# A change to a kernel

A Trainium2 kernel in raw Bass. Each change is traced through the code before it is run; then its result is given, and at the end why.

## The inputs

From the reference program:

~~~python
D_MODEL = 1024
BATCH = 1
SEQ = 256
DEPTH = 2
GRID_W = 64
CTX_LEN = 256
RMS_EPS = 1e-6
ROPE_BASE = 10000.0
FNET_GROUPS = 4
FNET_GROUP_DIM = 64
FNET_WIDTH = FNET_GROUPS * FNET_GROUP_DIM
NA_HEADS = 12
NA_HEAD_DIM = 64
NA_WIDTH = NA_HEADS * NA_HEAD_DIM
NA_KH = 8
NA_KW = 16
NA_KEYW = 2 * NA_KW
NA_NCB = GRID_W // NA_KW
AB_IN = FNET_WIDTH + 3 * NA_WIDTH
AB_OUT = FNET_WIDTH + NA_WIDTH
RET_HEADS = 4
RET_DK = D_MODEL // RET_HEADS
RET_DV = 2 * RET_DK
RET_QK = RET_HEADS * RET_DK
RET_V = RET_HEADS * RET_DV
RET_IN = 2 * RET_QK + 2 * RET_V
RET_CHUNK = 128
N_EXPERTS = 16
N_GROUPS = 4
EXPERTS_PER_GROUP = N_EXPERTS // N_GROUPS
TOP_K = 2
D_EXPERT = D_MODEL // 2
DEPTH_2 = 1
EPS = 1e-6
ATTN_GROUPS = ((128, 1), (512, 4), (2048, 16))
N_GROUPS_2 = 3
HEADS_PER_GROUP = 8
HEAD_DIM = 64
ATTN_WIDTH = HEADS_PER_GROUP * HEAD_DIM
N_ATTN_HEADS = N_GROUPS_2 * HEADS_PER_GROUP
ATTN_QKV_COLS = N_GROUPS_2 * 3 * ATTN_WIDTH
NUM_BUCKETS = 32
REL_MAX_DISTANCE = 1024
def setup_inputs(seed=0):
    out = dict(first_inputs(seed))
    for name, value in second_inputs(seed + 1).items():
        if name != "x":
            out[name + "_2"] = value
    return out
def setup_inputs(seed=0):
    import zlib
    import numpy as np
    out = dict(_drawn_inputs(seed))
    spreads = {}
    factors = {'na_rpb': 8.0,
     'norm_w_2': 3.946,
     'q_norm_w_2': 8.0,
     'k_norm_w_2': 8.0,
     'rel_bias_2': 3.478,
     'lb_fwd_2': 3.077,
     'lb_bwd_2': 3.207,
     'hg_norm_w_2': 8.0}
    for name, (base, spread) in spreads.items():
        noise = np.random.default_rng([zlib.crc32(name.encode()), seed]).standard_normal(out[name].shape)
        drawn = base * np.exp(spread * noise) if base else spread * noise
        out[name] = jnp.asarray(drawn.astype(out[name].dtype))
    for name, factor in factors.items():
        out[name] = (out[name] * factor).astype(out[name].dtype)
    return out
~~~

## The kernel

This version passes the check below. Parts that the changes do not touch are left out, as marked.

~~~python
from contextlib import ExitStack
import numpy as np
import concourse.bass as bass
from concourse import mybir
F32 = mybir.dt.float32
BF16 = mybir.dt.bfloat16
F32R = mybir.dt.float32r
I32 = mybir.dt.int32
U32 = mybir.dt.uint32
ALU = mybir.AluOpType
ACT = mybir.ActivationFunctionType
AX = mybir.AxisListType
P = 128
D = 1024
KT = D // P
SEQ = 256
T = 2 * SEQ
CTX, LAT = slice(0, SEQ), slice(SEQ, T)
SLOTS = 3
BLK = 4096
# ... lines 21 to 30 left out
EXPERTS = 16
AT_H = 8
# ... lines 33 to 35 left out
HG = 8
CH = 32
# ... lines 38 to 43 left out
B_MIXO = B_ADA1 + 4
# ... lines 45 to 49 left out
B_RETO = B_ADA4 + 8
B_MOE1 = B_RETO + 4
B_IB = B_MOE1 + 48
# ... lines 53 to 61 stand in the diff
    for name, n in parts:
        out[name] = slice(at, at + n)
        at += n
    return out, at
# ... lines 66 to 135 left out
def build(nc, w_all, h0, smalls, rpb, cst_d, ca_d, cb_d, cc_d, sel_d, toep_d, xtok_d, y_d, out_d):
    ctx = ExitStack()
    with ctx:
        def sb(name, cols):
            return ctx.enter_context(nc.sbuf_tensor(name, [P, cols], F32))
        def sem(name):
            return ctx.enter_context(nc.semaphore(name))
        ps = ctx.enter_context(nc.psum_tensor("ps", [P, 8, 512], F32))
# ... lines 144 to 150 stand in the diff
        XT_lo = ctx.enter_context(nc.sbuf_tensor("XT_lo", [P, KT * T], F32R))[:, :].rearrange("p (k t) -> p k t", k=KT)
        cst = sb("cst", CST_N)
        sm = sb("sm", SM_N)
        c2s = sb("c2s", 2 * KT + 32)
        modc = sb("modc", 2 * 96)[:, :].rearrange("p (l m s) -> p l m s", l=2, s=2)
        gains = sb("gains", 4 * 2 * KT)[:, :].rearrange("p (n m s) -> p n m s", n=4, s=2)
        inv_rms = sb("inv_rms", T)
        tiny = sb("tiny", 64)
        eps_col = tiny[:, 32:33]
        tick = ctx.enter_context(nc.sbuf_tensor("tick", [P, 32], mybir.dt.bfloat16))
# ... lines 161 to 166 stand in the diff
                      for n in ("w_hi", "w_lo"))
        x_hi, x_lo = (ctx.enter_context(nc.sbuf_tensor(n, [P, 2 * D], F32R))[:, :].rearrange("p (b k s) -> p b k s", b=2, k=KT)
                      for n in ("x_hi", "x_lo"))
        last_part = sb("last_part", 30400 - 16064 - 2 * BLK - 2 * 2 * D)
        def area(at, cols):
            assert at + cols <= 30400
            return arena[:, at:at + cols]
        def area_r(at, cols):
            assert at + cols <= 30400
            return arena_r[:, at:at + cols]
# ... lines 177 to 180 left out
        def as_f32(rounded):
            return rounded.bitcast(F32)
# ... lines 183 to 221 left out
        gR = area(14336, 4096).rearrange("p (m t) -> p m t", m=16)
# ... lines 223 to 236 left out
        q_b, g_b, zgA, zgB = z1[:, 2], z1[:, 3], z1[:, 4], z1[:, 5]
# ... lines 238 to 256 left out
        z2 = area(14336, 7168).rearrange("p (m t) -> p m t", m=28)
# ... lines 258 to 273 left out
        w_full = [sem(f"w_full{j}") for j in range(SLOTS)]
        w_free = [sem(f"w_free{j}") for j in range(SLOTS)]
        c2_ready, mod_ready, tick_ready = sem("c2_ready"), sem("mod_ready"), sem("tick_ready")
        nm_sq, nm_ms, nm_std, nm_tmp, nm_x = map(sem, ("nm_sq", "nm_ms", "nm_std", "nm_tmp", "nm_x"))
        nm_lo, dw_hi, dw_lo, dw_used = map(sem, ("nm_lo", "dw_hi", "dw_lo", "dw_used"))
        res_done = sem("res_done")
        dve_step = sem("dve_step")
        mx_mm, mx_ev = sem("mx_mm"), sem("mx_ev")
        fn_mm, fn_ev = sem("fn_mm"), sem("fn_ev")
        bias_ready = sem("bias_ready")
        sx_s, sx_neg, sx_e, sx_p, sx_t, sx_c, sx_o, sx_ev = map(sem, (
            "sx_s", "sx_neg", "sx_e", "sx_p", "sx_t", "sx_c", "sx_o", "sx_ev"))
        MIX_UNITS = 22
        rt_mm, rt_sig, gate_ready, gT_mm, gT_ev, gb_mm, gb_ev = map(sem, (
            "rt_mm", "rt_sig", "gate_ready", "gT_mm", "gT_ev", "gb_mm", "gb_ev"))
        up1, up3, silu_rdy, gated_rdy, hid_rdy, dn_mm, dn_free = map(sem, (
            "up1", "up3", "silu_rdy", "gated_rdy", "hid_rdy", "dn_mm", "dn_free"))
        xt_mm, xt_ev, x_st, sel_rdy, pos_mm, full_rdy, slots_rdy, ix_mm, ix_rdy = map(sem, (
            "xt_mm", "xt_ev", "x_st", "sel_rdy", "pos_mm", "full_rdy", "slots_rdy", "ix_mm", "ix_rdy"))
        f_x, f_xa, f_xd, f_u1, f_u3, f_s, f_h, f_ht, f_he, f_d, f_ya, f_hh, f_cmb, f_cT = map(sem, (
            "f_x", "f_xa", "f_xd", "f_u1", "f_u3", "f_s", "f_h", "f_ht", "f_he", "f_d", "f_ya", "f_hh", "f_cmb", "f_cT"))
        f_c = sem("f_c")
        hi_rdy, lo_rdy, split_used, mr_mm, mr_ev, mt_mm, mt_ev = map(sem, (
            "hi_rdy", "lo_rdy", "split_used", "mr_mm", "mr_ev", "mt_mm", "mt_ev"))
        xg_ld, y_st = ([[sem(f"{n}{i}{j}") for j in range(2)] for i in range(2)] for n in ("xg_ld", "y_st"))
        c_ld = [sem(f"c_ld{i}") for i in range(2)]
# ... lines 300 to 306 stand in the diff
            "lv_rdy", "gs_mm", "pt_rdy", "ho_mm", "ho_ev", "go_rdy", "hn_mm", "hn_std", "hb_mm", "hg_done"))
        lb_e, lb_s, tz_mm, tz_rdy, tz_st = map(sem, ("lb_e", "lb_s", "tz_mm", "tz_rdy", "tz_st"))
        z2_mm, z2_ev, v2_mm, v2_ev = map(sem, ("z2_mm", "z2_ev", "v2_mm", "v2_ev"))
        qn_mm, qn_std, qn_rcp, qn_bc, qn_done = map(sem, ("qn_mm", "qn_std", "qn_rcp", "qn_bc", "qn_done"))
        ya_mm, ya_ev, yb_mm, yb_ev, yo_mm, yo_ev, out_done = map(sem, (
            "ya_mm", "ya_ev", "yb_mm", "yb_ev", "yo_mm", "yo_ev", "out_done"))
# ... lines 313 to 320 stand in the diff
        AT_PAIRS = [(hp, q) for hp in range(AT_H // 2) for q in range(2)]
        AT0 = len(NA_PAIRS)
        def na_q(seg, q):
            return slice(seg * SEQ + q * P, seg * SEQ + (q + 1) * P)
        def half(h):
            return slice(HD * (h % 2), HD * (h % 2) + HD)
        def part_of(n, q, turned, of):
            s = of[:, (n % SLOTS) * BLK:(n % SLOTS + 1) * BLK]
            if turned:
                return s[:, q * 1024:(q + 1) * 1024].rearrange("p (k m) -> p k m", k=2)
            return s.rearrange("p (k m) -> p k m", k=KT)[:, :, q * P:(q + 1) * P]
        def mix_hi(p):
            return mix_w[p % 5].rearrange("p (k m) -> p k m", k=4 if 14 <= p < 16 else 2 if p >= 16 else KT)
        def mix_part(p, of):
            n = B_MIX + p // 4
            if 14 <= p < 16:
                s = of[:, (n % SLOTS) * BLK:(n % SLOTS + 1) * BLK].rearrange("p (k m) -> p k m", k=KT)
                return s[:, 4 * (p - 14):4 * (p - 14) + 4, SEQ:2 * SEQ]
            return part_of(n, p % 4, p >= 16, of)
        def mix_free(p):
# ... lines 341 to 346 stand in the diff
            return buf.rearrange("p (k m) -> p k m", k=2 if p // 4 in RET_V else KT)
        def ret_free(p):
            if p < 4 or p == 32:
                return None
            if p in (33, 34):
                return rp_mm, 32
# ... lines 353 to 358 left out
        def z_piece(p):
            if p < 8:
                return B_IB + p // 4, p % 4, True, area_r((18432 if p < 4 else 14336) + 1024 * (p % 4), 1024)
            if p < 56:
                at = 8192 + 1024 * (p % 4)
                if p >= 40 and p % 4 < 2 or p >= 48:
                    at = 24576 + 1024 * (p % 2)
# ... lines 366 to 400 left out
        def _(sp):
            sp.dma_start(sm[:, :], smalls).then_inc(ld_sm, 16)
            for j in range(SLOTS):
                sp.dma_start(slot(j), w_all[j]).then_inc(w_full[j], 16)
                if j == 0:
                    sp.dma_start(cst[:, :], cst_d).then_inc(ld_cst, 16)
                    sp.dma_start(hT, h0).then_inc(ld_h, 16)
            with sp.Fori(1, N_BLK // SLOTS) as i:
                for j in range(SLOTS):
                    sp.wait_ge(w_free[j], i)
                    sp.dma_start(slot(j), w_all[i * SLOTS + j]).then_inc(w_full[j], 16)
# ... lines 412 to 420 stand in the diff
                nt = 4 if layer == 0 else 2
                pool.wait_ge(ix_rdy, 2 * layer + 1)
                pool.wait_ge(x_st, 64 if layer == 0 else 96)
# ... lines 424 to 440 left out
            for layer in range(2):
                pool.wait_ge(res_done, 2 * layer + 1)
                by_load(pool, layer, gather, ungather)
                pool.wait_ge(res_done, 2 * layer + 2)
# ... lines 445 to 459 left out
        def _(pe):
            def arrive(n):
                pe.wait_ge(w_full[n % SLOTS], 16 * (n // SLOTS + 1))
            def chain(out, pairs):
                for i, (a, b) in enumerate(pairs):
                    last = nc.tensor.matmul(out, a, b, start=(i == 0), stop=(i == len(pairs) - 1))
                return last
            def release(n):
                nc.tensor.matmul(ps[0:32, 7, 0:2], tick[:, 0:32], tick[:, 0:2], start=True, stop=True).then_inc(
                    w_free[n % SLOTS], 1)
# ... lines 470 to 486 left out
            def mod_cols_of(a, bank, after=1):
# ... lines 488 to 490 left out
                at = 8 * (after - 1)
# ... lines 492 to 497 left out
            def three_terms(out, a_hi, a_lo, b_hi, b_lo, first, final):
                for i, (a, b) in enumerate(((a_hi, b_hi), (a_lo, b_hi), (a_hi, b_lo))):
                    last = nc.tensor.matmul(out, a, b, start=(first and i == 0), stop=(final and i == 2))
                return last
# ... lines 502 to 666 left out
            def experts(layer):
# ... lines 668 to 677 left out
                w2 = w[2].rearrange("p (k m) -> p k m", k=4)
# ... lines 679 to 709 left out
            for b in range(5):
                for m in range((4, 4, 4, 2, 0)[b]):
# ... lines 712 to 714 left out
                    w, w2 = mix_hi(unit), mix_part(unit, ring_r)
# ... lines 716 to 754 left out
            for i in range(len(NA_PAIRS) + 3):
                if i < len(NA_PAIRS):
                    seg, hp, q = NA_PAIRS[i]
# ... lines 758 to 767 left out
                    last.then_inc(sx_s, 1)
                if 0 <= i - 2 < len(NA_PAIRS):
# ... lines 770 to 772 left out
                    if u:
                        pe.wait_ge(sx_c, u)
# ... lines 775 to 779 left out
                    last.then_inc(sx_t, 1)
                if i >= 3:
                    u = i - 3
                    seg, hp, q = NA_PAIRS[u]
                    n = 4 if seg else 2
                    pe.wait_ge(sx_c, u + 1)
                    if u >= 2:
                        pe.wait_ge(sx_ev, u - 1)
                    for kt in range(n):
                        for e in range(2):
                            h = 2 * hp + e
                            last = nc.tensor.matmul(ps[half(e), 6 + u % 2, 0:P], Vt[:, kt, h * HD:(h + 1) * HD],
# ... lines 792 to 806 stand in the diff
            mod_rows_of(9, 5)
            mod_cols_of(8, 6)
            mod_cols_of(9, 6)
# ... lines 810 to 821 left out
            for b in range(12):
                n = B_RET + b
                for m in range(4):
                    if unit >= 4:
                        pe.wait_ge(rp_ev, unit - 3)
# ... lines 827 to 837 left out
                    else:
                        pe.wait_ge(dw_lo, DW_RET + unit + 1)
                        w, w2 = ret_hi(unit), part_of(n, m, False, ring_r)
# ... lines 841 to 861 left out
            for h in range(RET_H):
# ... lines 863 to 876 left out
                chain(ps[:, 4, 0:SEQ], [(ones, sqR[:, m]) for m in range(4)]).then_inc(rn_mm, 1)
# ... lines 878 to 881 left out
            for b in range(4):
                arrive(B_RETO + b)
                w = slot(B_RETO + b, "p (k m) -> p k m", k=16)
# ... lines 885 to 892 stand in the diff
            by_load(pe, 1, routed, dense)
            norm(4)
            norm(5)
            def z_tile(p, out, between=None):
                w, w2 = z_hi(p), z_part(p, ring_r)
                for k in range(KT):
                    last = three_terms(out, w[:, k], w2[:, k], z_x[:, k], XT_lo[:, k, LAT], k == 0, k == KT - 1)
# ... lines 900 to 904 left out
            for b in range(2):
                for tt in range(2):
                    for k in range(KT):
                        if b == 0 and tt == 0:
                            pe.wait_ge(nm_lo, LO_Z + k + 1)
                        if tt == 0 and k % 2 == 0:
                            pe.wait_ge(dw_lo, DW_Z + 4 * b + k // 2 + 1)
# ... lines 912 to 1001 left out
            for b in range(10):
                for hf in range(2):
# ... lines 1004 to 1006 left out
                    if b < 7:
                        for m in range(2):
                            if 1 <= 2 * u + m <= 4:
                                gla_spread(2 * u + m - 1)
                            elif 2 * u + m == 5:
                                pe.wait_ge(hg_done, 4)
                            pe.wait_ge(dw_lo, DW_Z + 56 + 2 * u + m + 1)
                            last = z_tile(56 + 2 * u + m, ps[:, u % 6, m * SEQ:(m + 1) * SEQ])
                        last.then_inc(z2_mm, 1)
                        if u >= 3:
                            sum_heads(u - 3)
                    else:
                        if u == 14:
                            sum_heads(11)
                        for k in range(KT):
# ... lines 1022 to 1024 left out
                            if hf == 0 and k % 2 == 0:
                                pe.wait_ge(dw_lo, DW_Z + 56 + p + 1)
                            last = z_rows(56 + p, k, hf, ps[:, u % 6, :])
                            if hf == 1 and k % 2 == 1 and k < KT - 1:
                                last.then_inc(dw_used, 1)
                        last.then_inc(z2_mm, 1)
# ... lines 1031 to 1036 stand in the diff
                    if i:
                        pe.wait_ge(sx_neg, AT0 + i)
                    for g in range(AT_G):
                        for e in range(2):
                            last = nc.tensor.matmul(ps[:, 2 * e + g // 2, (g % 2) * SEQ:(g % 2 + 1) * SEQ],
                                                    z2[half(e), 4 + 8 * g + hp, q * P:(q + 1) * P],
                                                    z2[half(e), 8 + 8 * g + hp, :], start=True, stop=True)
                    last.then_inc(sx_s, 1)
                if i >= 3:
                    u = i - 3
                    hp, q = AT_PAIRS[u]
                    pe.wait_ge(sx_c, AT0 + u + 1)
                    if u:
                        pe.wait_ge(sx_ev, AT0 + u)
# ... lines 1051 to 1057 left out
                    last.then_inc(sx_o, 1)
                if 0 <= i - 2 < len(AT_PAIRS):
                    u = i - 2
                    pe.wait_ge(sx_p, AT0 + u + 1)
                    for t in range(12):
# ... lines 1063 to 1095 stand in the diff
                a, b = NORM_COLS[i]
                if i == 0:
                    act.wait_ge(ld_h, 16)
                elif i < 5:
                    act.wait_ge(res_done, i)
                else:
                    act.wait_ge(nm_tmp, NORM_AT[5])
                for k in range(KT):
                    nc.scalar.activation(XT[:, k, a:b], hT[:, k, a:b], ACT.Square).then_inc(nm_sq, 1)
                act.wait_ge(nm_ms, i + 1)
                nc.scalar.activation(inv_rms[:, 0:b - a], ps[:, 7, 0:b - a], ACT.Sqrt, bias=eps_col, scale=1.0 / D).then_inc(nm_std, 1)
# ... lines 1107 to 1236 left out
            for u in range(22):
                act.wait_ge(mx_mm, u + 1)
# ... lines 1239 to 1252 left out
            for n, (seg, f) in enumerate((s, f) for s in range(2) for f in range(2)):
                act.wait_ge(fn_mm, 2 * n + 1)
                nc.scalar.activation(acs[:, 0], ps[:, 4, :].rearrange("p (t c) -> p t c", t=2), ACT.Copy).then_inc(fn_ev, 1)
# ... lines 1256 to 1261 stand in the diff
                    n2 = 2 * T if NA_PAIRS[u][0] else 2 * SEQ
                    act.wait_ge(sx_t, u + 1)
                    if u >= 2:
                        act.wait_ge(sx_o, u - 1)
                    nc.scalar.activation(probsT0[:, u % 2, 0:n2], ps[:, 4:6, :].rearrange("p b k -> p (b k)")[:, 0:n2],
                                         ACT.Copy).then_inc(sx_c, 1)
                if i < len(NA_PAIRS):
                    nk = T if NA_PAIRS[i][0] else SEQ
                    act.wait_ge(sx_neg, i + 1)
                    if i >= 2:
                        act.wait_ge(sx_t, i - 1)
                    for e in range(2):
                        last = nc.scalar.activation(probs0[:, i % 2, e, 0:nk], ps[:, 2 * (i % 2) + e, 0:nk], ACT.Exp,
# ... lines 1275 to 1280 stand in the diff
            norm_out(1)
            router(0)
            by_load(act, 0, routed, dense)
# ... lines 1284 to 1290 left out
            def ret_split(p):
                n = B_RET + p // 4
                if p % 4 == 0:
                    act.wait_ge(w_full[n % SLOTS], 16 * (n // SLOTS + 1))
                if ret_free(p):
                    act.wait_ge(*ret_free(p))
                nc.scalar.activation(ret_hi(p), part_of(n, p % 4, p // 4 in RET_V, ring), ACT.Copy).then_inc(dw_hi, 1)
# ... lines 1298 to 1345 left out
            def z_split(p):
                n, q, turned, buf = z_piece(p)
                if q == 0:
                    act.wait_ge(w_full[n % SLOTS], 16 * (n // SLOTS + 1))
                if z_free(p):
                    act.wait_ge(*z_free(p))
                nc.scalar.activation(z_hi(p), z_part(p, ring), ACT.Copy).then_inc(dw_hi, 1)
# ... lines 1353 to 1389 left out
            act.wait_ge(hn_mm, HG)
            nc.scalar.activation(r8, ps[0:HG, 6, 0:SEQ], ACT.Sqrt, bias=eps_col[0:HG], scale=1.0 / P).then_inc(hn_std, 1)
            for p in range(59, 61):
                z_split(p)
            for u in range(20):
                act.wait_ge(z2_mm, u + 1)
                src = ps[:, u % 6, :]
                if u < 2:
                    nc.scalar.activation(z2[:, 2 * u:2 * u + 2], src.rearrange("p (m t) -> p m t", m=2), ACT.Silu).then_inc(z2_ev, 1)
                elif u < 14:
                    nc.scalar.activation(z2[:, 2 * u:2 * u + 2], src.rearrange("p (m t) -> p m t", m=2), ACT.Copy)
                    if u >= 4:
                        act.wait_ge(qn_mm, u - 3)
                    nc.scalar.activation(sq2[:, u % 2], src, ACT.Square).then_inc(z2_ev, 1)
                else:
# ... lines 1405 to 1410 stand in the diff
                            z_split(p)
# ... lines 1412 to 1417 stand in the diff
                    if i >= 4:
                        act.wait_ge(sx_o, AT0 + i - 3)
                    nc.scalar.activation(probsT2, ps[:, 4:7, :].rearrange("p b k -> p (b k)"), ACT.Copy).then_inc(sx_c, 1)
                if i < len(AT_PAIRS):
                    act.wait_ge(sx_neg, AT0 + i + 1)
                    for e in range(2):
                        p2 = probs2[i % 3][:, e]
# ... lines 1425 to 1433 stand in the diff
            def link(ins):
                steps[0] += 1
                ins.then_inc(dve_step, 1)
                dve.wait_ge(dve_step, steps[0])
            def mods_out(a, bank, at=0):
                dve.wait_ge(mt_mm, 12 if a == 10 else a + 1)
                layer, m = a // 12, 4 * (a % 12)
                nc.vector.tensor_tensor(modc[:, layer, m:m + 4], ps[:, bank, at:at + 8].rearrange("p (m s) -> p m s", s=2),
                                        sm[:, SM["ada_b"]][:, 48 * layer + m:48 * layer + m + 4].unsqueeze(2).broadcast_to([P, 4, 2]),
                                        ALU.add).then_inc(mt_ev, 1)
# ... lines 1444 to 1515 left out
            def routed(layer):
# ... lines 1517 to 1524 left out
                at, val, top = rt2[:, 0:n16], rt2[:, 64:64 + n16], rt2[:, 128:128 + n16]
# ... lines 1526 to 1669 left out
            def mix_split(p):
                dve.wait_ge(dw_hi, p + 1)
                nc.vector.tensor_tensor(mix_part(p, ring_r), mix_part(p, ring), as_f32(mix_hi(p)), ALU.subtract).then_inc(dw_lo, 1)
            mix_split(0)
            dve.wait_ge(mod_ready, 1)
            for k in range(KT):
# ... lines 1676 to 1681 left out
                nc.vector.tensor_tensor(XT_lo[:, k], XT[:, k], as_f32(mix_x[:, k]), ALU.subtract).then_inc(nm_lo, 1)
# ... lines 1683 to 1686 left out
            for q in range(2):
# ... lines 1688 to 1690 left out
                bias_rdy = nc.vector.tensor_tensor(b, b, ca[:, CA["shut"]].unsqueeze(1).broadcast_to(shape), ALU.add)
                for p in (range(12, 16), range(16, 20))[q]:
                    mix_split(p)
# ... lines 1694 to 1699 stand in the diff
                    dve.wait_ge(sx_s, i + 1)
                    nc.vector.tensor_reduce(stat[:, 8 * i:8 * i + 2], ps[:, 2 * (i % 2):2 * (i % 2) + 2, 0:nk], AX.X, ALU.max,
                                            negate=True).then_inc(sx_neg, 1)
                if 0 <= i - 1 < len(NA_PAIRS):
                    u = i - 1
                    nk = T if NA_PAIRS[u][0] else SEQ
# ... lines 1706 to 1710 left out
                    last.then_inc(sx_p, 1)
                if i >= 3:
                    u = i - 3
# ... lines 1714 to 1720 stand in the diff
                    last = nc.vector.scalar_tensor_tensor(part, ps[:, m % 4, seg * SEQ:(seg + 1) * SEQ],
                                                          modc[:, 0, 16 + m, seg:seg + 1], part, ALU.mult, ALU.add)
                last.then_inc(mx_ev if m < 7 else res_done, 1)
# ... lines 1724 to 1726 left out
            def norm_lo(i, k, seg, n, hi):
# ... lines 1728 to 1731 left out
                nc.vector.tensor_tensor(XT_lo[:, k, seg * SEQ:(seg + 1) * SEQ], part, as_f32(hi[:, k]), ALU.subtract).then_inc(nm_lo, 1)
            def ret_split(p):
                n = B_RET + p // 4
                dve.wait_ge(dw_hi, DW_RET + p + 1)
                nc.vector.tensor_tensor(part_of(n, p % 4, p // 4 in RET_V, ring_r), part_of(n, p % 4, p // 4 in RET_V, ring),
                                        as_f32(ret_hi(p)), ALU.subtract).then_inc(dw_lo, 1)
# ... lines 1738 to 1742 left out
            for k in range(KT):
                nc.vector.tensor_tensor(XT[:, k, CTX], hT[:, k, CTX], inv_rms[:, CTX], ALU.mult).then_inc(nm_tmp, 1)
# ... lines 1745 to 1780 left out
            for h in range(RET_H):
                if h == 0:
                    dve.wait_ge(rp_mm, 48)
# ... lines 1784 to 1799 left out
                g = gR[:, 4 * h:4 * h + 4]
                link(nc.vector.tensor_tensor(g, g, irR.unsqueeze(1).broadcast_to([P, 4, SEQ]), ALU.mult))
                nc.vector.tensor_tensor(g, g, oR, ALU.mult).then_inc(rn_rdy, 1)
                for a in range(max(16, 15 + 2 * h), 17 + 2 * h):
# ... lines 1804 to 1812 stand in the diff
            def z_split(*ps_):
                for p in ps_:
                    dve.wait_ge(dw_hi, DW_Z + p + 1)
                    nc.vector.tensor_tensor(z_part(p, ring_r), z_part(p, ring), as_f32(z_hi(p)), ALU.subtract).then_inc(dw_lo, 1)
            norm(4)
            dve.wait_ge(nm_tmp, NORM_AT[5])
            z_split(*range(4))
            norm(5)
            for k in range(KT):
                dve.wait_ge(nm_x, NORM_AT[4] + k + 1)
                nc.vector.tensor_tensor(XT_lo[:, k, LAT], XT[:, k, LAT], as_f32(z_x[:, k]), ALU.subtract).then_inc(nm_lo, 1)
            z_split(*range(4, 12))
            def gla_decay(d):
                dve.wait_ge(z1_ev, 4 * (d + 1))
                for h in range(HG):
                    at = 8 * d + h
# ... lines 1829 to 1866 left out
            def gla_levels(d):
# ... lines 1868 to 1873 left out
                for n, x, first in ((L2K, bc, 2 * d), (L2Q, lf, 2 - 2 * d)):
                    of = x[:, d].rearrange("p h (j c t) -> p (h j) c t", j=2, t=CH)[:, :, first:first + 2]
# ... lines 1876 to 1912 left out
            for h in range(HG):
# ... lines 1914 to 1925 left out
                nc.vector.tensor_tensor(diag, diag, mrg.rearrange("p (k x) -> p k x", k=2), ALU.add).then_inc(pt_rdy, 1)
# ... lines 1927 to 1933 left out
            for i in range(HG // 2):
                dve.wait_ge(hb_mm, i + 1)
                g2 = g_b[:, 2 * i:2 * i + 2]
                nc.vector.tensor_tensor(g2, g2, ps[:, 6, :].rearrange("p (e t) -> p e t", e=2), ALU.mult).then_inc(hg_done, 1)
# ... lines 1938 to 1944 stand in the diff
                dve.wait_ge(qn_bc, v + 1)
                w = (tiny[:, 40:43] if v % 4 < 2 else sm[:, SM["kn"]])[:, v // 4:v // 4 + 1]
                z = z2[:, 4 + 2 * v:6 + 2 * v]
# ... lines 1948 to 1953 stand in the diff
                    dve.wait_ge(ld_bias2[i % 4], 32 * (i // 4 + 1))
                    if i >= 3:
                        dve.wait_ge(sx_t, AT0 + i - 2)
# ... lines 1957 to 1960 left out
                    last.then_inc(sx_neg, 1)
                if 0 <= i - 1 < len(AT_PAIRS):
                    u = i - 1
                    dve.wait_ge(sx_e, AT0 + u + 1)
# ... lines 1965 to 1969 left out
                if i >= 3:
                    u = i - 3
                    hp, q = AT_PAIRS[u]
# ... lines 1973 to 1986 stand in the diff
def columns_of(v):
    return np.ascontiguousarray(v.reshape(-1, P).T)
def weight_blocks(w, rows, cols):
    k, m = w.shape
    b = w.reshape(k // rows, rows // P, P, m // cols, cols)
    return b.transpose(0, 3, 2, 1, 4).reshape(-1, P, rows // P * cols)
def kernel(**inputs):
# ... lines 1994 to 1998 left out
    blocks = [ada[0], weight_blocks(a["mixab_w_in"][0], D, 512), ada[1], weight_blocks(a["mixab_w_out"][0], D, 512), ada[2]]
    def expert_blocks(layer):
        w1 = a["moe_w1"][layer].reshape(EXPERTS, KT, P, 512).transpose(0, 2, 1, 3).reshape(EXPERTS, P, BLK)
        w3 = a["moe_w3"][layer].reshape(EXPERTS, KT, P, 2, 256).transpose(0, 2, 3, 1, 4).reshape(EXPERTS, P, BLK)
        w2 = a["moe_w2"][layer].reshape(EXPERTS, 4, P, D).transpose(0, 2, 1, 3).reshape(EXPERTS, P, BLK)
# ... lines 2004 to 2007 left out
    qk = rw[:, :2048].reshape(D, 8, 2, 2, 64).transpose(0, 1, 3, 2, 4).reshape(D, 2048)
    blocks.append(weight_blocks(qk, D, 512))
    blocks.append(weight_blocks(rw[:, 2048:], D, 512))
    blocks.append(ada[4])
    blocks.append(weight_blocks(a["ret_w_out"][0], 2048, 256))
    blocks.append(expert_blocks(1))
# ... lines 2014 to 2021 stand in the diff
    rows = lambda v: np.broadcast_to(v.reshape(1, -1), (P, v.size))
    c2 = np.stack([columns_of(a["c_ctx"]), columns_of(a["c"][0])], -1).reshape(P, 2 * KT)
    rel = np.zeros((P, 24), a["rel_bias_2"].dtype)
# ... lines 2025 to 2037 left out
    args = {k: nc.dram_tensor(k, v.shape, F32, kind="ExternalInput").ap() for k, v in arrays.items()}
    args["toep_d"] = nc.dram_tensor("toep_d", (24, 512), F32, kind="Internal").ap()
    args["xtok_d"] = nc.dram_tensor("xtok_d", (T, D), F32, kind="Internal").ap()
    args["y_d"] = nc.dram_tensor("y_d", (EXPERTS * P, D), F32, kind="Internal").ap()
    args["out_d"] = nc.dram_tensor("out_d", (P, KT, SEQ), F32, kind="ExternalOutput").ap()
# ... lines 2043 to 2045 left out
~~~

## The check

Each version is built for the chip and then run in the instruction-level simulator with its race detector on. The run must end, and the outputs must be finite and agree with the reference within bounds. A version can fail by a data race, a semaphore race, a deadlock, NaN or inf, wrong values, a read of memory that it has not written, or a refusal by the build. The simulator fills memory that was never written with NaN and refuses most reads of bytes that still belong to an earlier tile. The race detector takes semaphore waits and drains, with what follows from them, as order. Queue order serves between TensorE's matmuls and transposes, except in the row-tile case below; on another engine it does not order a compute instruction's write after an earlier compute instruction's read, whatever the distance. It also counts as data races, when nothing orders them, two engines on one PSUM bank and 32-partition quadrant, reads included; two matmuls from different row tiles of one tiling mode into one bank and quadrant; and two Pool instructions in which different Q7 cores both read or both write the same 16 partitions, the cores being counted from each operand's start partition. A wait on an engine's compute instruction covers its earlier compute instructions. Most reads of SBUF or PSUM bytes last written under another tensor's name are refused, padding included.

## Change 1, to the kernel above

~~~diff
--- before.py
+++ after.py
@@ -53,9 +53,9 @@
 B_Z1 = B_IB + 2
 B_Z2 = B_Z1 + 12
 B_V2 = B_Z2 + 7
-B_PA = B_V2 + 3
-B_PB = B_PA + 1
-B_WO = B_PB + 2
+B_PB = B_V2 + 3
+B_PA = B_PB + 2
+B_WO = B_PA + 1
 N_BLK = B_WO + 2
 def columns(*parts):
     at, out = 0, {}
@@ -144,7 +144,10 @@
         with nc.sbuf_tensor("ring", [P, SLOTS * BLK], F32) as ring:
             pass
         ring_r = ctx.enter_context(nc.sbuf_tensor("ring_r", [P, SLOTS * BLK], F32R))
-        hT = sb("hT", KT * T)[:, :].rearrange("p (k t) -> p k t", k=KT)
+        with nc.sbuf_tensor("hT", [P, KT * T], F32) as hT_:
+            pass
+        hT = hT_[:, :].rearrange("p (k t) -> p k t", k=KT)
+        hT_r = ctx.enter_context(nc.sbuf_tensor("hT_r", [P, KT * T], F32R))[:, :].rearrange("p (k t) -> p k t", k=KT)
         with nc.sbuf_tensor("XT", [P, KT * T], F32) as XT_:
             pass
         XT = XT_[:, :].rearrange("p (k t) -> p k t", k=KT)
@@ -161,6 +164,8 @@
         with nc.sbuf_tensor("arena", [P, 30400], F32) as arena:
             pass
         with nc.sbuf_tensor("arena_r", [P, 30400], F32R) as arena_r:
+            pass
+        with nc.sbuf_tensor("below_lo", [P, 6144], F32), nc.sbuf_tensor("last_lo", [P, 4096], F32R) as last_lo:
             pass
         lower = ctx.enter_context(nc.sbuf_tensor("lower", [P, 16064], F32))
         w_hi, w_lo = (ctx.enter_context(nc.sbuf_tensor(n, [P, BLK], F32R))[:, :].rearrange("p (q c) -> p q c", q=4)
@@ -300,7 +305,7 @@
         rp_mm, rp_ev, rope_done, lg_ready, dk_arg, dk_exp, dk_rdy, rs_mm, rs_rdy, ro_mm, ro_ev, rn_mm, rn_std, rn_rdy = \
             map(sem, ("rp_mm", "rp_ev", "rope_done", "lg_ready", "dk_arg", "dk_exp", "dk_rdy", "rs_mm", "rs_rdy",
                       "ro_mm", "ro_ev", "rn_mm", "rn_std", "rn_rdy"))
-        y_mm, y_ev = sem("y_mm"), sem("y_ev")
+        xo_hi = sem("xo_hi")
         z1_mm, z1_ev, ib_mm, ib_ev = map(sem, ("z1_mm", "z1_ev", "ib_mm", "ib_ev"))
         f_rdy, lf_rdy, b_rdy, e_rdy = map(sem, ("f_rdy", "lf_rdy", "b_rdy", "e_rdy"))
         lv_rdy, gs_mm, pt_rdy, ho_mm, ho_ev, go_rdy, hn_mm, hn_std, hb_mm, hg_done = map(sem, (
@@ -313,8 +318,8 @@
         def slot(n, pattern=None, **kw):
             s = ring[:, (n % SLOTS) * BLK:(n % SLOTS + 1) * BLK]
             return s.rearrange(pattern, **kw) if pattern else s
-        DW_RET, DW_Z = 20, 20 + 48
-        LO_RET, LO_Z = KT, KT + 2 * KT
+        DW_MO, DW_RET, DW_Z, DW_LAST = 20, 28, 76, 76 + 96
+        LO_MO, LO_RET, LO_Z, LO_G, LO_AT, LO_ZG = 8, 16, 32, 40, 48, 52
         NORM_AT = [0, KT, 2 * KT, 4 * KT, 5 * KT, 6 * KT, 7 * KT]
         NORM_COLS = [(0, T), (0, T), (0, T), (SEQ, T), (SEQ, T), (SEQ, T)]
         NA_PAIRS = [(seg, hp, q) for seg in (1, 0) for hp in range(NA_H // 2) for q in range(2)]
@@ -341,6 +346,40 @@
             if p < 5:
                 return None
             return mx_mm, {19: 18}.get(p, p - 4)
+        mo_x = area_r(7168, 4096).rearrange("p (k t) -> p k t", k=KT)
+        mo_w = [area_r(at, 1024).rearrange("p (k m) -> p k m", k=KT) for at in (13312, 14336, 15360, 11264, 12288)]
+        def mixo_free(p):
+            if p < 3:
+                return None
+            return (sx_s, len(NA_PAIRS) // 2) if p < 5 else (mx_mm, MIX_UNITS + p - 4)
+        g_hi, g_lo = hT_r[:, :, CTX], last_lo[:, 0:2048].rearrange("p (k t) -> p k t", k=KT)
+        at_hi, at_lo = XT_lo[:, 0:4, CTX], XT_lo[:, 4:KT, CTX]
+        zg_hi, zg_lo = hT_r[:, :, CTX], last_lo[:, 2048:4096].rearrange("p (k t) -> p k t", k=KT)
+        def last_hi(p):
+            if p < 8 and p % 6 < 2:
+                return XT_lo[:, :, SEQ + p % 6 * P:SEQ + p % 6 * P + P]
+            at = 1024 * (p % 4 - 2) if p in (2, 3) else 1024 * (p - 2) if p < 6 else 1024 * (p % 4)
+            if 12 <= p < 16:
+                at = (12288, 26112, 27648, 4608)[p - 12]
+            return area_r(at, 1024).rearrange("p (k m) -> p k m", k=4 if 8 <= p < 12 else KT)
+        def last_part(p, of):
+            if p < 8:
+                return part_of(B_PB + p // 4, p % 4, False, of)
+            if p >= 12:
+                return part_of(B_WO + (p - 12) // 4, p % 4, False, of)
+            s = of[:, (B_PA % SLOTS) * BLK:(B_PA % SLOTS + 1) * BLK].rearrange("p (k m) -> p k m", k=4)
+            return s[:, :, (p - 8) * SEQ:(p - 7) * SEQ]
+        def last_free(p):
+            n = len(AT_PAIRS)
+            if p < 2:
+                return z2_mm, 20
+            if p < 6:
+                return sx_neg, AT0 + n
+            if p < 12:
+                return yb_mm, p - 5
+            if p < 16:
+                return (sx_o, AT0 + n) if p == 15 else (sx_t, AT0 + n)
+            return ya_mm, 2 * (p - 15)
         RET_V = range(4, 8)
         def ret_hi(p):
             buf = ret_w[p % 4 if p < 32 else 4 + (p - 32) % 3]
@@ -412,9 +451,10 @@
             for n in range(N_BLK - (N_BLK - SLOTS) % SLOTS, N_BLK):
                 sp.wait_ge(w_free[n % SLOTS], n // SLOTS)
                 sp.dma_start(slot(n), w_all[n]).then_inc(w_full[n % SLOTS], 16)
-            sp.wait_ge(yo_ev, KT)
-            sp.dma_start(out_d, XT[:, :, LAT]).then_inc(out_done, 16)
-            sp.wait_ge(out_done, 16)
+            for a, b in ((0, 4), (4, 7), (7, KT)):
+                sp.wait_ge(yo_ev, b)
+                sp.dma_start(out_d[:, a:b], XT[:, a:b, LAT]).then_inc(out_done, 16)
+            sp.wait_ge(out_done, 48)
         @block.gpsimd
         def _(pool):
             def gather(layer):
@@ -792,15 +832,20 @@
                                                     probsT0[:, u % 2, (e * n + kt) * P:(e * n + kt + 1) * P],
                                                     start=(kt == 0), stop=(kt == n - 1))
                     last.then_inc(sx_o, 1)
-            pe.wait_ge(sx_ev, len(NA_PAIRS))
             for b in range(2):
-                arrive(B_MIXO + b)
-                w = slot(B_MIXO + b, "p (k m) -> p k m", k=KT)
                 for m in range(4):
                     u = 4 * b + m
                     if u >= 4:
                         pe.wait_ge(mx_ev, MIX_UNITS + u - 3)
-                    chain(ps[:, u % 4, :], [(w[:, k, m * P:(m + 1) * P], XT[:, k]) for k in range(KT)]).then_inc(mx_mm, 1)
+                    pe.wait_ge(dw_lo, DW_MO + u + 1)
+                    w, w2 = mo_w[u % 5], part_of(B_MIXO + b, m, False, ring_r)
+                    for k in range(KT):
+                        if u == 0:
+                            pe.wait_ge(nm_lo, LO_MO + k + 1)
+                        last = three_terms(ps[:, u % 4, :], w[:, k], w2[:, k], mo_x[:, k], XT_lo[:, k], k == 0, k == KT - 1)
+                    last.then_inc(mx_mm, 1)
+                if b == 0:
+                    pe.wait_ge(sx_ev, len(NA_PAIRS))
                 release(B_MIXO + b)
             norm(1)
             mod_rows_of(8, 4)
@@ -885,8 +930,8 @@
                 for m in range(2):
                     u = 2 * b + m
                     if u >= 4:
-                        pe.wait_ge(y_ev, u - 3)
-                    chain(ps[:, u % 4, 0:SEQ], [(w[:, k, m * P:(m + 1) * P], gR[:, k]) for k in range(16)]).then_inc(y_mm, 1)
+                        pe.wait_ge(rp_ev, 48 + u - 3)
+                    chain(ps[:, u % 4, 0:SEQ], [(w[:, k, m * P:(m + 1) * P], gR[:, k]) for k in range(16)]).then_inc(rp_mm, 1)
                 release(B_RETO + b)
             norm(3)
             router(1)
@@ -1031,6 +1076,23 @@
                 release(B_Z2 + b)
             pe.wait_ge(qn_done, 12)
             pe.wait_ge(z2_ev, 20)
+            def last_tile(p, out, x_hi, x_lo, first_x=None, tile=slice(0, P)):
+                w, w2 = last_hi(p), last_part(p, ring_r)
+                pe.wait_ge(dw_lo, DW_LAST + p + 1)
+                n = 4 if 8 <= p < 12 else KT
+                for k in range(n):
+                    if first_x is not None:
+                        pe.wait_ge(nm_lo, first_x + k + 1)
+                    last = three_terms(out, w[:, k, tile], w2[:, k, tile], x_hi[:, k], x_lo[:, k], k == 0, k == n - 1)
+                return last
+            def gated_tile(m):
+                if m >= 4:
+                    pe.wait_ge(yb_ev, m - 3)
+                if m == 0:
+                    pe.wait_ge(sx_neg, AT0 + len(AT_PAIRS))
+                last_tile(m, ps[:, m % 4, 0:SEQ], g_hi, g_lo, LO_G if m == 0 else None).then_inc(yb_mm, 1)
+                if m % 4 == 3:
+                    release(B_PB + m // 4)
             for i in range(len(AT_PAIRS) + 3):
                 if i < len(AT_PAIRS):
                     hp, q = AT_PAIRS[i]
@@ -1063,33 +1125,21 @@
                         last = nc.tensor.transpose(ps[:, 4 + t // 4, t % 4 * P:(t % 4 + 1) * P],
                                                    probs2[u % 3][:, t // 6, t % 6 * P:(t % 6 + 1) * P], ident)
                     last.then_inc(sx_t, 1)
+                if i >= len(AT_PAIRS):
+                    gated_tile(i - len(AT_PAIRS))
             pe.wait_ge(sx_ev, AT0 + len(AT_PAIRS))
-            arrive(B_PA)
-            w = slot(B_PA, "p (k m) -> p k m", k=4)
+            for m in range(3, 8):
+                gated_tile(m)
+            pe.wait_ge(sx_c, AT0 + len(AT_PAIRS))
             for m in range(8):
-                if m >= 4:
-                    pe.wait_ge(ya_ev, m - 3)
-                chain(ps[:, m % 4, 0:SEQ], [(w[:, k, m * P:(m + 1) * P], z2[:, k]) for k in range(4)]).then_inc(ya_mm, 1)
+                if m >= 3:
+                    pe.wait_ge(ya_ev, m - 2)
+                last_tile(8 + m // 2, ps[:, 4 + m % 3, 0:SEQ], at_hi, at_lo, LO_AT if m == 0 else None,
+                          slice(m % 2 * P, m % 2 * P + P)).then_inc(ya_mm, 1)
             release(B_PA)
             for m in range(8):
-                if m % 4 == 0:
-                    arrive(B_PB + m // 4)
-                    w = slot(B_PB + m // 4, "p (k m) -> p k m", k=KT)
-                if m >= 2:
-                    pe.wait_ge(yb_ev, m - 1)
-                chain(ps[:, 4 + m % 2, 0:SEQ],
-                      [(w[:, k, (m % 4) * P:(m % 4 + 1) * P], g_b[:, k]) for k in range(KT)]).then_inc(yb_mm, 1)
-                if m % 4 == 3:
-                    release(B_PB + m // 4)
-            pe.wait_ge(yb_ev, KT)
-            for m in range(8):
-                if m % 4 == 0:
-                    arrive(B_WO + m // 4)
-                    w = slot(B_WO + m // 4, "p (k m) -> p k m", k=KT)
-                if m >= 4:
-                    pe.wait_ge(yo_ev, m - 3)
-                chain(ps[:, m % 4, 0:SEQ],
-                      [(w[:, k, (m % 4) * P:(m % 4 + 1) * P], zgA[:, k]) for k in range(KT)]).then_inc(yo_mm, 1)
+                pe.wait_ge(*((yo_ev, m - 3) if m >= 4 else (yb_ev, KT)))
+                last_tile(12 + m, ps[:, m % 4, 0:SEQ], zg_hi, zg_lo, LO_ZG if m == 0 else None).then_inc(yo_mm, 1)
         @block.scalar
         def _(act):
             def norm_in(i):
@@ -1256,6 +1306,20 @@
                 rows_out(4 + n, 6 + n % 2)
                 act.wait_ge(fn_mm, 2 * n + 2)
                 nc.scalar.activation(XT[:, f, seg * SEQ:(seg + 1) * SEQ], ps[:, 5, 0:SEQ], ACT.Copy).then_inc(fn_ev, 1)
+            def mixo_split(p):
+                n = B_MIXO + p // 4
+                if p % 4 == 0:
+                    act.wait_ge(w_full[n % SLOTS], 16 * (n // SLOTS + 1))
+                if mixo_free(p):
+                    act.wait_ge(*mixo_free(p))
+                nc.scalar.activation(mo_w[p % 5], part_of(n, p % 4, False, ring), ACT.Copy).then_inc(dw_hi, 1)
+            def mixo_x(k):
+                if k < 2:
+                    act.wait_ge(fn_ev, 8)
+                    act.wait_ge(sx_s, len(NA_PAIRS) // 2)
+                else:
+                    act.wait_ge(sx_ev, len(NA_PAIRS) // 2 + 2 * (k - 1))
+                nc.scalar.activation(mo_x[:, k], XT[:, k], ACT.Copy).then_inc(xo_hi, 1)
             for i in range(len(NA_PAIRS) + 2):
                 if 0 <= i - 2 < len(NA_PAIRS):
                     u = i - 2
@@ -1275,6 +1339,15 @@
                                                     bias=stat[:, 8 * i + e:8 * i + e + 1],
                                                     accum_out=stat[:, 8 * i + 2 + e:8 * i + 3 + e])
                     last.then_inc(sx_e, 1)
+                if i in (12, 14, 16, 18, 20):
+                    mixo_split(i // 2 - 6)
+                if i in (13, 15):
+                    mixo_x((i - 13) // 2)
+                if i >= 17 and i % 2:
+                    mixo_x((i - 13) // 2)
+            mixo_x(7)
+            for p in range(5, 8):
+                mixo_split(p)
             norm_in(1)
             rows_out(8, 4)
             rows_out(9, 5)
@@ -1405,6 +1478,9 @@
                     nc.scalar.activation(v2[:, (u - 14) // 2, u % 2], src, ACT.Copy).then_inc(z2_ev, 1)
                 for p in (range(61 + 2 * u, 63 + 2 * u) if u < 14 else range(0)):
                     z_split(p)
+                if 4 <= u < 12:
+                    act.wait_ge(hg_done, HG // 2)
+                    nc.scalar.activation(g_hi[:, u - 4], g_b[:, u - 4], ACT.Copy).then_inc(xo_hi, 1)
                 if u in (14, 16):
                     for p in range(89 + 4 * ((u - 14) // 2), 93 + 4 * ((u - 14) // 2)):
                         if p < 96:
@@ -1412,6 +1488,17 @@
                 if u == 13:
                     act.wait_ge(qn_mm, 12)
                     nc.scalar.activation(rr2, ps[0:48, 6, 0:SEQ], ACT.Sqrt, bias=eps_col[0:48], scale=1.0 / HD).then_inc(qn_std, 1)
+            def last_split(p):
+                n = B_PB + p // 4 if p < 8 else B_PA if p < 12 else B_WO + (p - 12) // 4
+                if p % 4 == 0:
+                    act.wait_ge(w_full[n % SLOTS], 16 * (n // SLOTS + 1))
+                act.wait_ge(*last_free(p))
+                nc.scalar.activation(last_hi(p), last_part(p, ring), ACT.Copy).then_inc(dw_hi, 1)
+            def attended_hi(hp):
+                act.wait_ge(sx_ev, AT0 + 2 * hp + 2)
+                nc.scalar.activation(at_hi[:, hp], z2[:, hp], ACT.Copy).then_inc(xo_hi, 1)
+            last_split(0)
+            last_split(1)
             for i in range(len(AT_PAIRS) + 2):
                 if i >= 3:
                     act.wait_ge(sx_t, AT0 + i - 2)
@@ -1425,9 +1512,23 @@
                         last = nc.scalar.activation(p2, p2, ACT.Exp, scale=-1.0, bias=stat2[:, 8 * i + e:8 * i + e + 1],
                                                     accum_out=stat2[:, 8 * i + 2 + e:8 * i + 3 + e])
                     last.then_inc(sx_e, 1)
+                if i in (5, 7, 9):
+                    attended_hi((i - 5) // 2)
+                if i >= len(AT_PAIRS):
+                    last_split(i - len(AT_PAIRS) + 2)
             act.wait_ge(sx_t, AT0 + len(AT_PAIRS))
             act.wait_ge(sx_o, AT0 + len(AT_PAIRS) - 1)
             nc.scalar.activation(probsT2, ps[:, 4:7, :].rearrange("p b k -> p (b k)"), ACT.Copy).then_inc(sx_c, 1)
+            last_split(4)
+            last_split(5)
+            attended_hi(3)
+            for p in range(6, 16):
+                last_split(p)
+            for m in range(8):
+                act.wait_ge(yb_ev, KT + m + 1)
+                nc.scalar.activation(zg_hi[:, m], zgA[:, m], ACT.Copy).then_inc(xo_hi, 1)
+                if m % 2:
+                    last_split(16 + m // 2)
         @block.vector
         def _(dve):
             steps = [0]
@@ -1694,6 +1795,14 @@
             bias_rdy.then_inc(bias_ready, 1)
             for a in range(4, 8):
                 mods_out(a, 3)
+            def mixo_split(p):
+                n = B_MIXO + p // 4
+                dve.wait_ge(dw_hi, DW_MO + p + 1)
+                nc.vector.tensor_tensor(part_of(n, p % 4, False, ring_r), part_of(n, p % 4, False, ring), as_f32(mo_w[p % 5]),
+                                        ALU.subtract).then_inc(dw_lo, 1)
+            def mixo_x(k):
+                dve.wait_ge(xo_hi, k + 1)
+                nc.vector.tensor_tensor(XT_lo[:, k], XT[:, k], as_f32(mo_x[:, k]), ALU.subtract).then_inc(nm_lo, 1)
             for i in range(len(NA_PAIRS) + 3):
                 if i < len(NA_PAIRS):
                     nk = T if NA_PAIRS[i][0] else SEQ
@@ -1714,7 +1823,14 @@
                     seg, hp, q = NA_PAIRS[u]
                     dve.wait_ge(sx_o, u + 1)
                     nc.vector.tensor_copy(XT[:, 2 + hp, na_q(seg, q)], ps[:, 6 + u % 2, 0:P]).then_inc(sx_ev, 1)
+                if i in (13, 15, 17, 19, 21):
+                    mixo_split((i - 13) // 2)
+                if i in (14, 16) or i >= 18 and i % 2 == 0:
+                    mixo_x((i - 14) // 2)
+            mixo_x(7)
             for m in range(8):
+                if m < 3:
+                    mixo_split(5 + m)
                 dve.wait_ge(mx_mm, MIX_UNITS + m + 1)
                 for seg in range(2):
                     part = hT[:, m, seg * SEQ:(seg + 1) * SEQ]
@@ -1804,9 +1920,9 @@
                     mods_out(a, 6)
             mods_out(23, 6)
             for m in range(8):
-                dve.wait_ge(y_mm, m + 1)
+                dve.wait_ge(rp_mm, 48 + m + 1)
                 nc.vector.scalar_tensor_tensor(hT[:, m, LAT], ps[:, m % 4, 0:SEQ], modc[:, 1, 16 + m, 1:2], hT[:, m, LAT],
-                                               ALU.mult, ALU.add).then_inc(y_ev if m < 7 else res_done, 1)
+                                               ALU.mult, ALU.add).then_inc(rp_ev if m < 7 else res_done, 1)
             norm(3)
             router(1)
             by_load(dve, 1, routed, dense)
@@ -1938,7 +2054,12 @@
                 if i in (1, 2):
                     z_split(58 + i)
             link(nc.vector.tensor_scalar(tiny[:, 40:43], sm[:, SM["qn"]], -0.125, None, ALU.mult))
-            z_split(*range(61, 89))
+            for p in range(61, 89):
+                z_split(p)
+                if 69 < p < 86 and p % 2 == 0:
+                    k = (p - 70) // 2
+                    dve.wait_ge(xo_hi, KT + k + 1)
+                    nc.vector.tensor_tensor(g_lo[:, k], g_b[:, k], as_f32(g_hi[:, k]), ALU.subtract).then_inc(nm_lo, 1)
             dve.wait_ge(qn_std, 1)
             nc.vector.reciprocal(rr2, rr2).then_inc(qn_rcp, 1)
             for v in range(12):
@@ -1948,6 +2069,17 @@
                 nc.vector.scalar_tensor_tensor(z, z, w, ps[:, 6, :].rearrange("p (m t) -> p m t", m=2),
                                                ALU.mult, ALU.mult).then_inc(qn_done, 1)
                 z_split(*{0: (89,), 1: (90,), 2: (91, 92), 6: (93,), 7: (94,), 8: (95,)}.get(v, ()))
+            def last_split(p):
+                dve.wait_ge(dw_hi, DW_LAST + p + 1)
+                nc.vector.tensor_tensor(last_part(p, ring_r), last_part(p, ring), as_f32(last_hi(p)), ALU.subtract).then_inc(dw_lo, 1)
+            def attended_lo(hp):
+                dve.wait_ge(xo_hi, 2 * KT + hp + 1)
+                nc.vector.tensor_tensor(at_lo[:, hp], z2[:, hp], as_f32(at_hi[:, hp]), ALU.subtract).then_inc(nm_lo, 1)
+            def gated_out(m):
+                dve.wait_ge(yb_mm, m + 1)
+                nc.vector.tensor_tensor(zgB[:, m], zgB[:, m], ps[:, m % 4, 0:SEQ], ALU.mult).then_inc(yb_ev, 1)
+            last_split(0)
+            last_split(1)
             for i in range(len(AT_PAIRS) + 3):
                 if i < len(AT_PAIRS):
                     dve.wait_ge(sx_s, AT0 + i + 1)
@@ -1973,14 +2105,33 @@
                     dve.wait_ge(sx_o, AT0 + u + 1)
                     part = z2[:, hp, q * P:(q + 1) * P]
                     nc.vector.tensor_tensor(part, part, ps[:, 7, 0:P], ALU.mult).then_inc(sx_ev, 1)
+                if i in (6, 8, 10):
+                    attended_lo((i - 6) // 2)
+                if 8 <= i < 10:
+                    last_split(i - 6)
+            last_split(4)
+            last_split(5)
+            attended_lo(3)
+            for m in range(8):
+                gated_out(m)
+                if m < 6:
+                    last_split(6 + m)
+            for p in range(12, 16):
+                last_split(p)
+            def summed_lo(m):
+                dve.wait_ge(xo_hi, 2 * KT + 4 + m + 1)
+                nc.vector.tensor_tensor(zg_lo[:, m], zgA[:, m], as_f32(zg_hi[:, m]), ALU.subtract).then_inc(nm_lo, 1)
             for m in range(8):
                 dve.wait_ge(ya_mm, m + 1)
-                nc.vector.tensor_tensor(zgA[:, m], zgA[:, m], ps[:, m % 4, 0:SEQ], ALU.mult).then_inc(ya_ev, 1)
-            dve.wait_ge(ya_ev, KT)
-            for m in range(8):
-                dve.wait_ge(yb_mm, m + 1)
-                link(nc.vector.tensor_tensor(zgB[:, m], zgB[:, m], ps[:, 4 + m % 2, 0:SEQ], ALU.mult))
+                nc.vector.tensor_tensor(zgA[:, m], zgA[:, m], ps[:, 4 + m % 3, 0:SEQ], ALU.mult).then_inc(ya_ev, 1)
+                if m:
+                    summed_lo(m - 1)
+                dve.wait_ge(ya_ev, m + 1)
                 nc.vector.tensor_tensor(zgA[:, m], zgA[:, m], zgB[:, m], ALU.add).then_inc(yb_ev, 1)
+                if m % 2 and m > 1:
+                    last_split(16 + m // 2 - 1)
+            summed_lo(KT - 1)
+            last_split(19)
             for m in range(8):
                 dve.wait_ge(yo_mm, m + 1)
                 nc.vector.tensor_tensor(XT[:, m, LAT], hT[:, m, LAT], ps[:, m % 4, 0:SEQ], ALU.add).then_inc(yo_ev, 1)
@@ -2014,8 +2165,8 @@
     w2 = weight_blocks(a["w_in_2"][0], D, 512)
     order = [16, 17, 12, 13, 14, 15, 10, 11, 18, 19, 20, 21, 22, 23, 9, 0, 1, 3, 4, 6, 7, 2, 5, 8]
     blocks.append(w2[order])
+    blocks.append(weight_blocks(a["w_proj_b_2"][0], D, 512))
     blocks.append(weight_blocks(a["w_proj_a_2"][0], 512, D))
-    blocks.append(weight_blocks(a["w_proj_b_2"][0], D, 512))
     blocks.append(weight_blocks(a["w_out_2"][0], D, 512))
     w_all = np.concatenate(blocks)
     h0 = np.concatenate([a["ctx"][0], a["x"][0]]).T.reshape(KT, P, T).transpose(1, 0, 2)
~~~

### Trace

1. Hunks, in order.
- Blocks: `B_PB`(2), `B_PA`(1), `B_WO`(2) reordered.
- SBUF names: `hT_r` over `hT`; `last_lo` (F32R) over arena columns 6144..10240.
- Semaphores: `y_mm`, `y_ev` go, `xo_hi` comes.
- Offsets: new `DW_*` and `LO_*`.
- Helpers: `mo_x`, `mo_w`, `g_hi`, `at_hi`, `zg_hi`, `last_hi`, `last_part`, `last_free`.
- SP: output in three DMAs on `out_done`.
- PE: mix output in three F32R terms, banks 0..3; retention output moved to `rp_mm`/`rp_ev`; final projections split, banks 0..3 and 4..6.
- ACT and DVE: matching splits and evacuations.
- Host: weight block order.

2. Counts. `nm_lo`: 8 from the first norm, 8 from `mixo_x` (LO_RET 16), 16 (LO_Z 32), 8 (LO_G 40), 8 (LO_AT 48), 4 (LO_ZG 52), 8, ending at 60. `dw_lo`: 20, +8=28, +48=76, +96=172, then 20. `xo_hi`: 8, 16, 20, 28, and DVE waits `KT+k+1`, `2*KT+hp+1`, `2*KT+4+m+1`. All agree.

3. Does the mix phase cycle? ACT i=12 makes split 0, DVE i=13 subtracts it. ACT i=13 does `mixo_x(0)`, DVE i=14 waits `xo_hi` 1. ACT i=17 does `mixo_x(2)` and waits `sx_ev` 12+2=14, given by DVE i=16 for u=13. That needs PE i=16, whose `sx_c` 14 came at ACT i=15. ACT i=25 does k=6 with `sx_ev` 22, from u=21 at DVE i=24. Tail `mixo_x(7)` needs 24. Tile k=2+hp is complete at 12+2(hp+1), which equals 12+2(k-1). No cycle.

4. The up-front `pe.wait_ge(sx_ev, len(NA_PAIRS))` is gone. Who protects banks 0..3? PE has waited `sx_c` 24, an ACT instruction after Exp of pair 23, and ACT had waited `sx_neg` 24 from DVE. Both readers are behind it. Bank 7, written by `release`, is read by DVE; the moved `sx_ev` wait stands before `release(B_MIXO)`.

5. Mix weights: five buffers, p=5 waits `mx_mm` 23. PE u=0 needs splits 0 and all of `nm_lo` 16, both earlier. DVE m=0 does split 5, then evacuates; PE u=4 waits `mx_ev` 23. PE u=7 needs split 7 at DVE m=2. The `mo_x` and `mo_w` arena tenants are left out; columns 7168..13312 are 6144 wide, the size of 2 x 12 x 256 latent bias, and are guarded by `sx_s` 12, the last latent score. `XT_lo[:, 0]` is overwritten after a DVE wait on `sx_s`, which covers the older PE reads.

6. Retention output: PE waits `rp_ev` 49 upwards, DVE waits `rp_mm` 49 upwards. `wait_ge(rp_mm, 48)` exists before. That `rp_ev` stands at exactly 48 is in lines left out.

7. `g_hi` on `hT_r[:, :, CTX]`: does anything still read ctx columns of `hT`? Later printed reads are LAT. ACT u=4 waits `hg_done` 4; PE spreads heads by u=2, so it is reached. ACT u=4 splits 69, 70, then k=0; DVE takes k=0 after p=70, k=7 after p=84. They match.

8. Where does `last_lo` lie? `z_piece` leaves 8192..10240 from p=40 and 10240..12288 from p=48, exactly as `z1[:, 4]` and `z1[:, 5]` are produced, which points to z1 at 0..12288. Then `g_b` is 6144..8192 and `zgA` 8192..10240, so `g_lo` and `zg_lo` are in place. Is any old name read afterwards? `g_lo[:, k]` follows ACT's copy through `xo_hi`; the gated product no longer reads `g_b`. `summed_lo(m)` follows ACT's copy and the add of m, and `zgA[:, m]` has no later reader. PE reads `last_lo` only, so names match.

9. Weight buffers. p=0,1 in `XT_lo` LAT wait `z2_mm` 20. p=6,7 reuse them at `yb_mm` 1, 2. p=8..11 reuse 0..4096 from tiles 2..5 at `yb_mm` 3..6. p=16..19 reuse at `ya_mm` 2,4,6,8, each after both half tiles. p=2..5 wait the last `sx_neg`, fitting bias storage; p=12..14 wait `sx_t` (probs) and p=15 `sx_o` (transposed probs). Those addresses are left out, but the eight 1536-column regions fit that reading.

10. Attention interleave. ACT i=5 waits `sx_ev` AT0+2, from DVE i=4, fed by PE i=4 and ACT i=4. ACT i=9 waits AT0+6 from DVE i=8, whose output needs `sx_c` AT0+6 at the start of ACT i=8. PE i=8 runs `gated_tile(0)` in bank 0 after the last `sx_neg`, so DVE has read the scores; Exp works on SBUF. Tile 2 at PE i=10 needs split 2, made at DVE i=8. Tile 4 needs `yb_ev` 1, after the DVE loop, which needs nothing of PE later than `sx_o` of PE i=10. Closed.

11. Blocks. `B_PB`, `B_PB+1` and `B_PA` enter slots freed by the three V2 blocks; `B_WO` follows `release(B_PB)` after tile 3, `B_WO+1` after tile 7. ACT asks for WO at p=12, and tile 7 depends on splits up to 7 and `yb_ev` 4, all before. The host order is b, a, out. `release` writes bank 7 after `sx_ev` is complete.

12. Projection a: banks 4..6 after ACT's last `sx_c`; reuse at m=3 waits `ya_ev` 1, whose DVE read was bank 4. DVE's add reads `zgB[:, m]` written by `gated_out`: the old `link` is gone. `dve.wait_ge(ya_ev, m + 1)` waits on a later DVE instruction, and such a wait covers the earlier one. Closed. `zg_hi` overwrites `g_hi` after `yb_ev` 9, behind `yb_mm` 8.

13. Last projection: m=0..3 wait `yb_ev` 8, so banks 0..3 are read out. DVE splits 16, 17, 18 at m=3, 5, 7, then 19; ACT makes 16 at m=1 with `ya_mm` 2. No circle. DVE `summed_lo(m-1)` needs ACT's m-1 copy, behind `yb_ev` KT+m, already given.

14. Output: `out_done` has one wait, 48, the sum of three DMAs, so no partial value is used. Slices 0:4, 4:7, 7:8 cover the tensor. F32R operands are written by ACT or DVE into F32R tensors, and arithmetic is hi*hi + lo*hi + hi*lo, finer than the check is likely to need.

15. Weighing: no printed line fails. The riskiest new access is the in-place `zg_lo` over `zgA`, closed by the `xo_hi` wait in `summed_lo`. The remaining doubt is unseen layout and the `rp_ev` total. A pass is forecast.

Verdict before the run: it passes the check (chance of passing: 80 in 100).

### Result

The version passed the check. It also gave the right result on a Trainium2 chip.

## Why change 1 passed

A near version read memory that it had not written, or went out of bounds:

~~~text
RuntimeError: Attempt to read data for sbuf tensor hT (id: 8) accessed memory that's potentially conflicting with
  - hT_r (line 150, 
~~~

From that version to this one:

~~~diff
--- before.py
+++ after.py
@@ -165,4 +165,6 @@
             pass
         with nc.sbuf_tensor("arena_r", [P, 30400], F32R) as arena_r:
+            pass
+        with nc.sbuf_tensor("below_lo", [P, 6144], F32), nc.sbuf_tensor("last_lo", [P, 4096], F32R) as last_lo:
             pass
         lower = ctx.enter_context(nc.sbuf_tensor("lower", [P, 16064], F32))
@@ -351,7 +353,7 @@
                 return None
             return (sx_s, len(NA_PAIRS) // 2) if p < 5 else (mx_mm, MIX_UNITS + p - 4)
-        g_hi, g_lo = hT_r[:, :, CTX], hT_r[:, :, LAT]
+        g_hi, g_lo = hT_r[:, :, CTX], last_lo[:, 0:2048].rearrange("p (k t) -> p k t", k=KT)
         at_hi, at_lo = XT_lo[:, 0:4, CTX], XT_lo[:, 4:KT, CTX]
-        zg_hi, zg_lo = hT_r[:, :, CTX], hT_r[:, :, LAT]
+        zg_hi, zg_lo = hT_r[:, :, CTX], last_lo[:, 2048:4096].rearrange("p (k t) -> p k t", k=KT)
         def last_hi(p):
             if p < 8 and p % 6 < 2:
~~~

The easiest place to break was the home of the low halves. The last loop still adds the residual: `nc.vector.tensor_tensor(XT[:, m, LAT], hT[:, m, LAT], ps[:, m % 4, 0:SEQ], ALU.add)`. The latent columns of `hT` must therefore stay intact, under the name `hT`, to the end.

The near version had `g_lo` and `zg_lo` at `hT_r[:, :, LAT]`. The DVE subtractions into them replace the residual, and the simulator refused a read of `hT` whose bytes conflict with `hT_r`. The message does not name the reading line; likely it is this residual add. The rule that bytes last written under another name are refused comes from the check and the message. The lost residual follows from the code alone; the near version on a chip is not run.

Here `below_lo` (6144 columns) puts `last_lo` at arena columns 6144 to 10240, likely the bytes of `g_b` and `zgA` (`z1[:, 3]` and `z1[:, 4]`; the layout of `z1` is left out). Each is dead once split: ACT copies the high half, DVE waits on `xo_hi`, then subtracts in place, and PE reads only the halves. The high halves go over `hT_r[:, :, CTX]`, and no printed read of `hT`'s context columns follows them.

The trace in hindsight. The forecast was right. Steps 7 and 8 decided it: later printed reads of `hT` are `LAT`, and `last_lo` takes bytes with no later reader. The trace did not say outright that the residual add is what forbids using `LAT`. Recounted: `nm_lo` reaches 40, 48, 52 and 60, `xo_hi` 28, and `last_split(16)` falls at m=3. Steps 5, 6, 8 and 9 rested on left-out lines: the tenants under `mo_x` and `mo_w`, the total of `rp_ev`, the layout of `z1`, and the attention regions. The pass settles those doubts for the simulator, and the right result on the chip speaks for the same layout there.

To carry over. When scratch is placed over part of a tensor through a second name, list every later read under the first name by column range, the final residual add included, and allow only the range that has none before its bytes are written again under the first name.
